# A change to a kernel

A Trainium2 kernel in raw Bass. Each change is traced through the code before it is run; then its result is given, and at the end why.

## The inputs

From the reference program:

~~~python
D_MODEL = 2048
BATCH = 1
SEQ = 512
DEPTH = 1
DEC_BATCH = 8
DEC_SEQ = 8
PAST_LEN = 1024
PAGE_SIZE = 128
MIX_WIDTH = D_MODEL
GLA_WIDTH = MIX_WIDTH // 2
SWA_WIDTH = MIX_WIDTH - GLA_WIDTH
GLA_HEADS = 4
GLA_DK = (GLA_WIDTH // 2) // GLA_HEADS
GLA_DV = GLA_WIDTH // GLA_HEADS
GLA_GATE_RANK = 16
GLA_TAU = 16.0
GLA_CHUNK = 64
SWA_HEAD_DIM = 64
SWA_HEADS = SWA_WIDTH // SWA_HEAD_DIM
SWA_KV_HEADS = 2
SWA_GROUP = SWA_HEADS // SWA_KV_HEADS
WINDOW = 128
SWA_BLOCK = WINDOW
ROPE_THETA = 10000.0
PEER_N_KEYS = 128
PEER_EXPERTS = PEER_N_KEYS * PEER_N_KEYS
PEER_HEADS = 8
PEER_QDIM = 128
PEER_HALF = PEER_QDIM // 2
PEER_TOPK = 16
PEER_TOKEN_BLOCK = 128
EPS = 1e-6
NEG_INF = -1e30
PROJ_SPLITS = (GLA_HEADS * GLA_DK,
               GLA_HEADS * GLA_DK,
               GLA_WIDTH,
               GLA_WIDTH,
               GLA_GATE_RANK,
               SWA_WIDTH,
               SWA_KV_HEADS * SWA_HEAD_DIM,
               SWA_KV_HEADS * SWA_HEAD_DIM)
def setup_inputs(seed: int = 0) -> dict:
    key = jax.random.key(seed)
    ks = jax.random.split(key, 20)
    f = jnp.float32
    n = lambda i, shape, scale: jax.random.normal(ks[i], shape, f) * scale
    win_c = min(WINDOW, PAST_LEN)
    return {
        'x_prompt': n(0, (BATCH, SEQ, D_MODEL), 1.0),
        'x_sample': n(1, (DEC_BATCH, DEC_SEQ, D_MODEL), 1.0),
        'state_gla': n(2, (DEPTH, DEC_BATCH, GLA_HEADS, GLA_DK, GLA_DV), 0.5),
        'cache_win_k': n(3, (DEPTH, DEC_BATCH, win_c, SWA_KV_HEADS, SWA_HEAD_DIM), 1.0),
        'cache_win_v': n(4, (DEPTH, DEC_BATCH, win_c, SWA_KV_HEADS, SWA_HEAD_DIM), 1.0),
        'g_attn': 1.0 + n(5, (DEPTH, D_MODEL), 0.02),
        'w_in': n(6, (DEPTH, D_MODEL, PROJ_WIDTH), D_MODEL ** -0.5),
        'w_gate_up': n(7, (DEPTH, GLA_GATE_RANK, GLA_HEADS * GLA_DK), GLA_GATE_RANK ** -0.5),
        'b_gate': n(8, (DEPTH, GLA_HEADS * GLA_DK), 0.1),
        'g_gla_out': 1.0 + n(9, (DEPTH, GLA_DV), 0.02),
        'attn_sinks': n(10, (DEPTH, SWA_HEADS), 0.5),
        'w_out': n(11, (DEPTH, MIX_WIDTH, D_MODEL), MIX_WIDTH ** -0.5),
        'g_ffn': 1.0 + n(12, (DEPTH, D_MODEL), 0.02),
        'w_peer_q': n(13, (DEPTH, D_MODEL, PEER_HEADS * PEER_QDIM), D_MODEL ** -0.5),
        'peer_sub_keys': n(14, (DEPTH, PEER_HEADS, 2, PEER_N_KEYS, PEER_HALF), PEER_HALF ** -0.5),
        'peer_u': n(15, (DEPTH, PEER_EXPERTS, D_MODEL), D_MODEL ** -0.5),
        'peer_v': n(16, (DEPTH, PEER_EXPERTS, D_MODEL), PEER_HEADS ** -0.5),
        'g_final': 1.0 + n(17, (D_MODEL,), 0.02),
    }
def setup_inputs(seed=0):
    import zlib
    import numpy as np
    out = dict(_drawn_inputs(seed))
    spreads = {}
    factors = {'g_gla_out': 3.362, 'attn_sinks': 7.112, 'g_final': 7.967, 'g_ffn': 3.727}
    for name, (base, spread) in spreads.items():
        noise = np.random.default_rng([zlib.crc32(name.encode()), seed]).standard_normal(out[name].shape)
        drawn = base * np.exp(spread * noise) if base else spread * noise
        out[name] = __import__('jax').numpy.asarray(drawn.astype(out[name].dtype))
    for name, factor in factors.items():
        out[name] = (out[name] * factor).astype(out[name].dtype)
    return out
~~~

## The kernel

This version passes the check below. Parts that the changes do not touch are left out, as marked.

~~~python
from contextlib import ExitStack
import concourse.bass as bass
from concourse import mybir
ALU = mybir.AluOpType
ACT = mybir.ActivationFunctionType
AX_X = mybir.AxisListType.X
F32 = mybir.dt.float32
F32R = mybir.dt.float32r
U32 = mybir.dt.uint32
P = 128
D = 2048
KC = D // P
SEQ = 512
DEC_BATCH, DEC_SEQ = 8, 8
# ... lines 15 to 17 left out
TILES = 5
STRIDE = (TOKENS - P) // (TILES - 1)
W_IN_SLICES = 14
HALF = TOKENS // 2
HI, LO = 0, 1
# ... lines 23 to 27 left out
SWA_HEADS, HD, KV = 16, 64, 2
PAIRS = SWA_HEADS // 2
WINDOW = 128
# ... lines 31 to 39 left out
PROJ = SV0 + KV * HD
N_KEYS = 128
PHEADS = 8
TOPK = 16
# ... lines 44 to 47 left out
def stage(nc):
    ctx = ExitStack()
    sems = []
    def clear():
        nc.clear_and_free_semaphores(sems)
        nc.all_engine_barrier()
    ctx.callback(clear)
    def sb(name, shape, dt=F32):
        return ctx.enter_context(nc.sbuf_tensor(name, shape, dt))
    def sem(name):
        sems.append(nc.alloc_semaphore(name))
        return sems[-1]
    return ctx, sb, sem
# ... lines 61 to 71 left out
def product(pe, out, stationary, moving):
    for k in range(KC):
        for n, (a, b) in enumerate(PASSES):
            last = pe.matmul(out, stationary(a, k), moving(b, k), start=(k == 0 and n == 0),
                             stop=(k == KC - 1 and n == len(PASSES) - 1))
    return last
def norm_transpose(nc, c, name, src, gain, weights, first):
    ctx, sb, sem = stage(nc)
    with ctx:
        rows = sb(name + "_rows", [P, 2, D])
# ... lines 82 to 86 left out
        summed, meaned, rooted, inverted = (sem(name + "_" + s) for s in ("summed", "meaned", "rooted", "inverted"))
        scaled_ready, turned, moved, rounded, split = (
            sem(name + "_" + s) for s in ("scaled_ready", "turned", "moved", "rounded", "split"))
        first_here, first_rounded, first_split = (sem(name + "_first_" + s) for s in ("here", "rounded", "split"))
        const_here = sem(name + "_const_here")
        consts = [(c.ident, c.d.ident), (c.g_attn, c.d.g_attn), (c.g_ffn, c.d.g_ffn)]
        block = ctx.enter_context(nc.Block())
        raw, hi, lo = first
        @block.gpsimd
        def _(pool):
            pool.wait_ge(loaded[0], 16)
            pool.sem_inc(c.held, 1)
            pool.dma_start(raw[:, :, :], weights[0]).then_inc(first_here, 16)
            with pool.Fori(0, TILES - 1) as i:
                pool.wait_ge(first_rounded, i + 1)
                pool.sem_inc(c.held, 1)
                at = slice(None), bass.ds(i * 4, 4), slice(None)
                pool.tensor_tensor(lo[at], raw[at], hi[at].bitcast(F32), ALU.subtract).then_inc(first_split, 1)
        @block.sync
        def _(sp):
            def load(i, s, more):
                sp.wait_ge(scaled_ready, i + 1)
                sp.sem_inc(c.held, 1)
                sp.dma_start(rows[:, s, :], src[bass.ds(i * STRIDE, P), :]).then_inc(loaded[s], 16)
            each_tile(sp, load)
# ... lines 112 to 183 left out
    ctx, sb, sem = stage(nc)
    with ctx:
        slices, cols = weights.shape[0], weights.shape[3]
        raw = [first[0], sb(name + "_raw", [P, KC, cols])]
        w = [[first[1 + part], sb(name + tag, [P, KC, cols], F32R)] for part, tag in ((HI, "_hi"), (LO, "_lo"))]
        out = sb(name + "_out", [P, TILES, cols])
        raw_here = [sem(f"{name}_raw_here{s}") for s in range(2)]
        rounded, split = sem(name + "_rounded"), sem(name + "_split")
        stored, out_free = [[sem(f"{name}_{x}{t}") for t in range(TILES)] for x in ("stored", "out_free")]
        summed, moved = sem(name + "_summed"), sem(name + "_moved")
        block = ctx.enter_context(nc.Block())
        @block.sync
        def _(sp):
            def load(n, s, more):
                if more:
                    sp.wait_ge(split, n + 1)
                    sp.sem_inc(c.held, 1)
                    sp.dma_start(raw[1 - s][:, :, :], weights[bass.ds(n + 1, 1)].rearrange("a p k n -> (a p) k n")).then_inc(raw_here[1 - s], 16)
            in_pairs(sp, slices, load)
# ... lines 203 to 215 left out
        def _(act):
            def hi(n, s, more):
                if more:
                    act.wait_ge(raw_here[1 - s], n * 8 + (16 - 8 * s))
                    act.wait_ge(summed, n * TILES + 2 * TILES)
                    act.activation(w[HI][1 - s][:, :, :], raw[1 - s][:, :, :], ACT.Copy).then_inc(rounded, 1)
            in_pairs(act, slices, hi)
# ... lines 223 to 251 left out
    ctx, sb, sem = stage(nc)
    with ctx:
        raw = sb("mh_raw", [P, 2, KC, P])
# ... lines 255 to 262 left out
        rounded, split, summed, moved = sem("mh_rounded"), sem("mh_split"), sem("mh_summed"), sem("mh_moved")
        squared, tallied, cleared, whole = sem("mh_squared"), sem("mh_tallied"), sem("mh_cleared"), sem("mh_whole")
        meaned, rooted, inverted, scaled = sem("mh_meaned"), sem("mh_rooted"), sem("mh_inverted"), sem("mh_scaled")
        hi_ready, lo_ready, lo_too = sem("mh_hi_ready"), sem("mh_lo_ready"), sem("mh_lo_too")
        block = ctx.enter_context(nc.Block())
        first_here, first_rounded, first_split = (sem("mh_first_" + s) for s in ("here", "rounded", "split"))
        first_raw, first_hi, first_lo = first
# ... lines 270 to 275 left out
        def _(sp):
            def load(n, s, more):
                sp.wait_ge(split, n + 1)
                sp.sem_inc(c.held, 1)
                sp.dma_start(raw[:, s], c.d.w_out[bass.ds(n, 1)].rearrange("a p k n -> (a p) k n")).then_inc(here[s], 16)
                sp.sem_inc(c.held, 1)
                sp.dma_start(h_t[:, bass.ds(n, 1), :], c.d.x_t[:, bass.ds(n, 1), :]).then_inc(here[s], 16)
            in_pairs(sp, KC, load)
            sp.dma_start(first_raw[:, :, :], next_weights[0]).then_inc(first_here, 16)
# ... lines 285 to 315 left out
            def step(n, s, more):
                if more:
                    lo(n + 1, 1 - s)
                pool.wait_ge(squared, n + 1)
                pool.wait_ge(tallied, n + 2)
                pool.sem_inc(c.held, 1)
                pool.tensor_tensor(squares, squares, square[:, s, :], ALU.add).then_inc(tallied, 1)
# ... lines 323 to 332 left out
            def step(n, s, more):
                dve.wait_ge(here[s], n * 16 + 16 * (2 - s))
                for half in range(2):
                    dve.wait_ge(summed, n * 2 + (4 + half + 1))
                    dve.sem_inc(c.held, 1)
                    columns = h_t[:, bass.ds(n, 1), half * HALF:(half + 1) * HALF]
                    dve.tensor_tensor(columns, c.bank[:, 2 * s + half, 0:HALF].unsqueeze(1), columns, ALU.add).then_inc(moved, 1)
# ... lines 340 to 367 left out
            def step(n, s, more):
                pe.wait_ge(split, n + 3)
                for half in range(2):
                    pe.wait_ge(moved, n * 2 + (half + 1))
                    product(pe, c.bank[:, 2 * s + half, 0:HALF], lambda part, k: w[part][:, s, k, :],
                            lambda part, k: c.act[part][:, k, half * HALF:(half + 1) * HALF]).then_inc(summed, 1)
# ... lines 374 to 380 left out
def attend(nc, c, kind):
# ... lines 382 to 384 left out
    CL = GLA_CHUNK if prompt else DEC_SEQ
# ... lines 386 to 388 left out
    ctx, sb_, sem_ = stage(nc)
    per = {}
    def sb(name, shape, dt=F32):
        return sb_(kind + "_" + name, shape, dt)
    def sem(name, n=1):
        s = sem_(kind + "_" + name)
        per[id(s)] = n
        return s
    with ctx:
# ... lines 398 to 450 left out
        const_here = sem("const_here")
# ... lines 452 to 475 left out
        kept, stored = sem("kept", 3), sem("stored")
        new_here = sem("new_here", 32 * NB)
        old_here = sem("old_here", 16 * 5)
        first_ready = sem("first_ready")
        k2_ready = sem("k2_ready", NB)
        block = ctx.enter_context(nc.Block())
        b0, b2, b3, b7 = (c.bank[:, n, :] for n in (0, 2, 3, 7))
        def wait(eng, s, i, n=None):
# ... lines 484 to 543 left out
            def load(t, dst, src, here, first, end):
                at = bass.ds(t * P, P) if prompt else slice(SEQ, TOKENS)
                sp.sem_inc(c.held, 1)
                sp.dma_start(dst[0:T, first:end], src[at, first:end]).then_inc(here, 16)
# ... lines 548 to 893 left out
        def _(pe):
# ... lines 895 to 903 left out
            def linear_attention(i):
# ... lines 905 to 921 left out
                if prompt:
                    for n, bank in ((0, 4), (1, 0)):
                        rows = slice(n * CL, (n + 1) * CL)
# ... lines 925 to 958 left out
            def scores_of_keys(i):
# ... lines 960 to 967 left out
                if prompt:
# ... lines 969 to 974 left out
                    for h in range(SWA_HEADS):
# ... lines 976 to 978 left out
                        rows = slice(par * HD, (par + 1) * HD)
# ... lines 980 to 983 left out
                else:
# ... lines 985 to 998 left out
                    for b in range(NB):
                        n = b // 2
                        wait(pe, k_t_ready, i, b + 1)
                        for g in range(KV):
                            for par in range(2):
                                rows = slice(par * HD, (par + 1) * HD)
# ... lines 1005 to 1052 left out
            def body(i):
# ... lines 1054 to 1060 left out
                else:
                    linear_attention(i)
                    turn_linear(i)
                    scores_of_keys(i)
# ... lines 1065 to 1075 stand in the diff
        @block.sync
        def _(sp):
            def load(h, s, more):
                if more:
                    sp.wait_ge(split, h + 1)
                    sp.sem_inc(c.held, 1)
                    sp.dma_start(raw[1 - s][:, :, :], c.d.w_peer_q[bass.ds(h + 1, 1)].rearrange("a p k n -> (a p) k n")).then_inc(raw_here[1 - s], 16)
            in_pairs(sp, PHEADS, load)
        @block.scalar
        def _(act):
            def hi(h, s, more):
                if more:
                    act.wait_ge(raw_here[1 - s], h * 8 + (16 - 8 * s))
                    act.wait_ge(summed, h * 2 + 4)
                    act.activation(w[HI][1 - s][:, :, :], raw[1 - s][:, :, :], ACT.Copy).then_inc(rounded, 1)
            in_pairs(act, PHEADS, hi)
        @block.gpsimd
        def _(pool):
            def lo(h, s, more):
                if more:
                    pool.wait_ge(rounded, h + 1)
                    pool.tensor_tensor(w[LO][1 - s][:, :, :], raw[1 - s][:, :, :], w[HI][1 - s][:, :, :].bitcast(F32),
                                       ALU.subtract).then_inc(split, 1)
            in_pairs(pool, PHEADS, lo)
# ... lines 1100 to 1111 left out
        def _(pe):
            def products(h, s, more):
                pe.wait_ge(split, h + 2)
                for n in range(2):
                    pe.wait_ge(moved, h * 2 + (n + 1))
                    product(pe, c.bank[:, 2 * s + n, 0:HALF], lambda part, k: w[part][s][:, k, :],
                            lambda part, k: c.act[part][:, k, n * HALF:(n + 1) * HALF]).then_inc(summed, 1)
            pe.sem_inc(summed, 4)
            in_pairs(pe, PHEADS, products)
SPARSE = 2 * P
AHEAD = -(-N_KEYS * SPARSE // TOKENS)
# ... lines 1123 to 1145 stand in the diff
        rank = sb("rt_rank", [P, 2, SEL], U32)
        rankf = sb("rt_rankf", [P, 2, SEL])
        rank16 = sb("rt_rank16", [P, TOPK])
        number = sb("rt_number", [P, N_KEYS])
# ... lines 1150 to 1160 stand in the diff
        compared, summed, gated, tallied = (
            sem("rt_" + x) for x in ("compared", "summed", "gated", "tallied"))
# ... lines 1163 to 1203 stand in the diff
                act.wait_ge(scored, i + 1)
                act.activation(query[:, :, :], c.query_t[:, :, ROUTE_TILES[i]:ROUTE_TILES[i] + P], ACT.Copy).then_inc(query_ready, 1)
# ... lines 1206 to 1212 stand in the diff
            def u_hi(r, s, h):
                act.wait_ge(raw_here[s], r * 8 + 8 * (2 - s))
# ... lines 1215 to 1240 stand in the diff
                    scores(i + 1)
# ... lines 1242 to 1249 stand in the diff
                for h in range(2):
# ... lines 1251 to 1264 stand in the diff
            def steps(instructions):
                for make in instructions:
# ... lines 1267 to 1341 left out
            def keep(d):
                at = ROUTE_TILES[SPARSE_TILES + d] - SPARSE
                dve.wait_ge(turned, d + 1)
                dve.tensor_copy(c.picks_t[:, :, at:at + P],
# ... lines 1346 to 1352 stand in the diff
            dve.tensor_tensor(own[:, :], c.ident[:, :], number[:, :], ALU.mult).then_inc(token_ready, 1)
# ... lines 1354 to 1358 left out
            def turn(i):
# ... lines 1360 to 1364 left out
                if i < SPARSE_TILES:
                    addresses(i)
                else:
                    keep(i - SPARSE_TILES)
            pick_keys(0)
# ... lines 1370 to 1375 stand in the diff
                pe.wait_ge(query_ready, i + 1)
                pe.wait_ge(score_ready, i + 1)
                for h in range(PHEADS):
                    for half in range(2):
                        rows = slice(64 * half, 64 * half + 64)
# ... lines 1381 to 1384 left out
            def turn_picks(i):
                pe.wait_ge(gated, i + 1)
                pe.wait_ge(tallied, i * 2 + 2)
                if i > SPARSE_TILES:
                    pe.wait_ge(moved, i - SPARSE_TILES)
# ... lines 1390 to 1404 stand in the diff
            pe.sem_inc(hot_ready, 2)
            scores(0)
            rows(pe, 0, EARLY_ROWS, row)
# ... lines 1408 to 1511 stand in the diff
        fetched = sb("fetched", [P, 2, D])
        total = sb("total", [P, D])
        at = sb("at", [P, 2, 2 * FETCH], U32)
        hot_s = sb("hot_s", [P, FETCH])
        coef_s = sb("coef_s", [P, FETCH])
        u_here, v_here, fetched_here = [[sem(f"{x}_here{s}") for s in range(2)] for x in ("u", "v", "fetched")]
        g_here, hot_s_here, at_ready = sem("g_here"), sem("hot_s_here"), sem("at_ready")
        u_rounded, u_split, v_rounded, v_split = sem("u_rounded"), sem("u_split"), sem("v_rounded"), sem("v_split")
        dotted, hot_ready, weighed = sem("dotted"), sem("hot_ready"), sem("weighed")
# ... lines 1521 to 1523 left out
        block = ctx.enter_context(nc.Block())
        row_elements = sparse_hot(c).unsqueeze(1)
        def v_slot(part, s):
            return c.act[part][:, 8 * s:8 * s + 8, 0:SPARSE]
        def v_chunk(part, s, r, m):
            return c.act[part][:, 8 * s + 2 * r + m // 2, m % 2 * P:m % 2 * P + P]
        @block.sync
# ... lines 1531 to 1537 stand in the diff
                    "(r e) d -> e r d", e=P)).then_inc(v_here[s], 16)
            def load_gates(n):
# ... lines 1540 to 1551 stand in the diff
            load_gates(2)
            for n in range(6, 8):
                sp.wait_ge(u_split, n - 1)
                load_u(n, n % 2)
# ... lines 1556 to 1575 left out
        def _(pool):
# ... lines 1577 to 1602 left out
            def store(i):
                pool.wait_ge(taken, (i + 1) * SEL + 2)
                pool.dma_start(c.d.proj[i * P:(i + 1) * P, 0:D], total[:, :]).then_inc(total_stored, 16)
# ... lines 1606 to 1614 left out
            store(1)
            pool.wait_ge(total_stored, 32)
        @block.scalar
        def _(act):
# ... lines 1619 to 1625 stand in the diff
                act.activation(v_slot(HI, s), raw_v[:, s].rearrange("e r (a d) -> e (r a) d", d=SPARSE), ACT.Copy).then_inc(v_rounded, 1)
            def gelu(n, r):
                act.wait_ge(dotted, n + 3)
                act.activation(hot[:, r, :], c.bank[:, r % 2, 0:DENSE], ACT.Gelu).then_inc(hot_ready, 1)
            def coef_hi(b):
# ... lines 1631 to 1640 stand in the diff
            coef_hi(0)
            def turn(b, last):
                for q in range(ROWS):
                    if last < 2:
                        if q == 0:
                            act.wait_ge(coef_split, b + 1)
                        gelu(b * ROWS + (q + 4), q)
# ... lines 1648 to 1654 stand in the diff
                turn(b, 0)
            turn(BLOCKS - 2, 1)
            turn(BLOCKS - 1, 2)
        @block.vector
# ... lines 1659 to 1665 stand in the diff
                                  v_slot(HI, s).bitcast(F32), ALU.subtract).then_inc(v_split, 1)
            def weigh(n, r, loads):
                dve.wait_ge(hot_ready, n + 1)
                dve.wait_ge(g_here, loads)
                x = hot[:, r, :].rearrange("p (g t) -> p g t", t=GROUP)
                dve.tensor_tensor(x, x, gates[:, :, r % 2, :], ALU.mult).then_inc(weighed, 1)
# ... lines 1672 to 1686 left out
            def add(b, q, m):
                dve.wait_ge(mixed, b * (ROWS * CHUNKS) + (q * CHUNKS + m + 1 + CHUNKS))
                y = c.y_t[:, q * CHUNKS + m, :]
                dve.tensor_tensor(y, y, c.bank[:, 4 + m, 0:DENSE], ALU.add).then_inc(added, 1)
# ... lines 1691 to 1693 left out
            dve.sem_inc(coef_s_ready, 1)
# ... lines 1695 to 1702 stand in the diff
            weigh(3, 3, 32)
# ... lines 1704 to 1733 left out
        def _(pe):
            def dots(n, s, reused=True):
# ... lines 1736 to 1742 stand in the diff
                for m in range(CHUNKS):
                    pe.wait_ge(added, b * (ROWS * CHUNKS) + (q * CHUNKS + m + 1))
                    for r in range(ROWS):
                        for n, (a, z) in enumerate(PASSES):
                            last = pe.matmul(c.bank[:, 4 + m, 0:DENSE], v_chunk(a, q % 2, r, m), coef[z][:, r, :],
# ... lines 1748 to 1761 left out
def finish(nc, c):
    ctx, sb, sem = stage(nc)
    with ctx:
        h = sb("fi_h", [P, 2, KC, P])
        rows = sb("fi_rows", [P, SPARSE_TILES, D])
# ... lines 1767 to 1771 left out
        summed, meaned, rooted, inverted, scaled = (sem("fi_" + s) for s in ("summed", "meaned", "rooted", "inverted", "scaled"))
        h_here, stored = [[sem(f"fi_{x}{s}") for s in range(2)] for x in ("h_here", "stored")]
        block = ctx.enter_context(nc.Block())
# ... lines 1775 to 1779 left out
        def _(sp):
            sp.dma_start(rows[:, :, :], c.d.proj[0:SPARSE, 0:D].rearrange("(i p) d -> p i d", p=P)).then_inc(rows_here, 16)
            for i, at in enumerate(ROUTE_TILES):
                if i >= 2:
                    sp.wait_ge(turned, i - 1)
                sp.dma_start(h[:, i % 2], c.d.h_t[:, :, at:at + P]).then_inc(h_here[i % 2], 16)
        @block.gpsimd
        def _(pool):
            for i, at in enumerate(ROUTE_TILES):
                pool.wait_ge(scaled, i + 1)
                skip = ROUTE_TILES[i - 1] + P - at if i else 0
                pool.dma_start(c.d.y[at + skip:at + P, :], out[skip:P, i % 2, :]).then_inc(stored[i % 2], 16)
            for s in range(2):
                pool.wait_ge(stored[s], 16 * ((TILES + 1 - s) // 2))
# ... lines 1794 to 1846 left out
def build(nc, d):
    c = Chip()
    c.d = d
    with ExitStack() as ctx:
        c.bank = ctx.enter_context(nc.psum_tensor("bank", [P, 8, 512], F32))
# ... lines 1852 to 1855 left out
        c.held = ctx.enter_context(nc.semaphore("held"))
        c.table = ctx.enter_context(nc.sbuf_tensor("table", [P, SPARSE_TILES * BATCHES + 1, 2 * FETCH], U32))
        c.gate_s = ctx.enter_context(nc.sbuf_tensor("gate_s", [P, SPARSE_TILES * BATCHES, FETCH], F32))
        with ExitStack() as projection:
            first = [projection.enter_context(nc.sbuf_tensor("slice_" + name, [P, KC, PROJ // W_IN_SLICES], dt))
                     for name, dt in (("raw", F32), ("hi", F32R), ("lo", F32R))]
            norm_transpose(nc, c, "norm1", d.x, c.g_attn, d.w_in, first)
# ... lines 1863 to 1879 stand in the diff
    s, t = np.arange(T)[:, None], np.arange(T)[None, :]
# ... lines 1881 to 1893 left out
def _masks():
# ... lines 1895 to 1898 left out
    first = np.where(s >= WINDOW, later, masked)
# ... lines 1900 to 1902 left out
def kernel(**inputs):
# ... lines 1904 to 1915 left out
    def rows(v):
        return put(np.broadcast_to(v.reshape(1, -1), (P, v.size)))
    tri_p, suf_p, ind_p, inside_p, _ = _chunk_arrays(P, GLA_CHUNK)
    tri_s, suf_s, ind_s, inside_s, own = _chunk_arrays(SAMPLES, DEC_SEQ)
    first, later, sample = _masks()
    sinks = a["attn_sinks"][0]
    by_row = sinks.reshape(KV, PAIRS // KV, 2).transpose(0, 2, 1).reshape(-1)
    arrays = {
# ... lines 1924 to 1943 left out
    arrays = {k: put(v) for k, v in arrays.items()}
# ... lines 1945 to 1974 left out
~~~

## The check

Each version is built for the chip and then run in the instruction-level simulator with its race detector on. The run must end, and the outputs must be finite and agree with the reference within bounds. A version can fail by a data race, a semaphore race, a deadlock, NaN or inf, wrong values, a read of memory that it has not written, or a refusal by the build. The simulator fills memory that was never written with NaN and refuses most reads of bytes that still belong to an earlier tile.

## Change 1, to the kernel above

~~~diff
--- before.py
+++ after.py
@@ -1065,11 +1065,10 @@
                     turn_probs(i)
                 mix(i)
             loop(pe, body)
-def expert_queries(nc, c, first):
+def expert_queries(nc, c, slots):
     ctx, sb, sem = stage(nc)
     with ctx:
-        raw = [first[0], sb("pq_raw", [P, KC, P])]
-        w = [[first[1 + part], sb("pq" + tag, [P, KC, P], F32R)] for part, tag in ((HI, "_hi"), (LO, "_lo"))]
+        raw, w = [slot[0] for slot in slots], [[slot[1 + part] for slot in slots] for part in (HI, LO)]
         raw_here = [sem(f"pq_raw_here{s}") for s in range(2)]
         rounded, split, summed, moved = sem("pq_rounded"), sem("pq_split"), sem("pq_summed"), sem("pq_moved")
         block = ctx.enter_context(nc.Block())
@@ -1123,23 +1122,36 @@
 DENSE = TOKENS - SPARSE
 SPARSE_TILES = SPARSE // P
 ROUTE_TILES = (0, P, 2 * P, 3 * P, TOKENS - P)
-EARLY_ROWS = 12
-TILE_ROWS = 16
+EARLY_ROWS = 8
+TILE_ROWS = 12
 FETCH = 8
 BATCHES = SEL // FETCH
+GROUP = 64
+GROUPS = DENSE // GROUP
+STEP = 8
+GROUP_STEPS = GROUP // STEP
+GROUP_ROWS = 12
+LATE = EARLY_ROWS + TILES * TILE_ROWS
+FIRST_ROWS = 2
 def sparse_hot(c):
     return c.d.hot.rearrange("r e t -> (r e t)")[0:N_KEYS * P * SPARSE]
-def route(nc, c, slot0):
+def route(nc, c, raw, u):
     ctx, sb, sem = stage(nc)
     HP = 2 * PHEADS
     with ctx:
-        query = sb("rt_query", [P, PHEADS, P])
-        keys = sb("rt_keys", [P, PHEADS, N_KEYS])
-        score = sb("rt_score", [P, HP, N_KEYS])
+        space = sb("rt_space", [P, N_KEYS * GROUP])
+        out = space[:, :].rearrange("p (i t) -> p i t", t=GROUP)
+        query, keys = (space[:, n * PHEADS * P:(n + 1) * PHEADS * P].rearrange("p (h n) -> p h n", n=P) for n in range(2))
+        score, pair, hit = (space[:, n * HP * P:(n + 1) * HP * P] for n in range(1, 4))
+        score = score.rearrange("p (s n) -> p s n", n=N_KEYS)
+        pair = pair.rearrange("p (h n) -> p h n", h=PHEADS)
+        hits = [x.rearrange("p h (a b) -> p h a b", b=TOPK) for x in (pair, hit.rearrange("p (h n) -> p h n", h=PHEADS))]
+        second = c.query_t[:, :, :].rearrange("p h t -> p (h t)")[:, 0:2 * STEP * N_KEYS].rearrange(
+            "p (s t n) -> p s t n", s=2, t=STEP)
+        first = sb("rt_first", [P, 2, STEP, N_KEYS])
         top = sb("rt_top", [P, HP, TOPK])
         top_at = sb("rt_top_at", [P, HP, TOPK], U32)
         top_atf = sb("rt_top_atf", [P, 2, HP, TOPK])
-        pair = sb("rt_pair", [P, PHEADS, TOPK * TOPK])
         best = sb("rt_best", [P, PHEADS, TOPK])
         best_at = sb("rt_best_at", [P, PHEADS, TOPK], U32)
         weight = sb("rt_weight", [P, 2, PHEADS, TOPK])
@@ -1150,11 +1162,8 @@
         own = sb("rt_own", [P, N_KEYS])
         token = sb("rt_token", [P, SPARSE_TILES])
         expert = sb("rt_expert", [P, 2, SEL])
-        hits = [pair[:, :, :].rearrange("p h (a b) -> p h a b", b=TOPK), sb("rt_hit", [P, PHEADS, TOPK, TOPK])[:, :, :, :]]
         picks = sb("rt_picks", [P, 3, SEL])
         total = sb("rt_total", [P, 2, PHEADS])
-        raw = [slot0[0], sb("rt_raw", [P, KC, P])]
-        u = [[slot0[1 + part], sb("rt_u" + tag, [P, KC, P], F32R)] for part, tag in ((HI, "_hi"), (LO, "_lo"))]
         hot = sb("rt_hot", [P, 2, SPARSE])
         const_here, query_ready, scored, score_ready = sem("rt_const"), sem("rt_query_ready"), sem("rt_scored"), sem("rt_score_ready")
         found, shifted, exped = sem("rt_found"), sem("rt_shifted"), sem("rt_exped")
@@ -1163,41 +1172,54 @@
         turned, moved, tabled, token_ready = (sem("rt_" + x) for x in ("turned", "moved", "tabled", "token_ready"))
         keyed = sem("rt_keyed")
         raw_here, hot_stored = [[sem(f"rt_{x}{s}") for s in range(2)] for x in ("raw_here", "hot_stored")]
-        u_rounded, u_split, dotted, hot_ready = (
-            sem("rt_" + x) for x in ("u_rounded", "u_split", "dotted", "hot_ready"))
+        u_rounded, u_split_pool, u_split_dve, dotted, hot_ready = (
+            sem("rt_" + x) for x in ("u_rounded", "u_split_pool", "u_split_dve", "dotted", "hot_ready"))
+        first_ready, second_ready, arrayed, arrays_moved, gates_stored = (
+            sem("rt_" + x) for x in ("first_ready", "second_ready", "arrayed", "arrays_moved", "gates_stored"))
         block = ctx.enter_context(nc.Block())
         four = [P, PHEADS, TOPK, TOPK]
         halves = [slice(h * (KC // 2), (h + 1) * (KC // 2)) for h in range(2)]
         stored_hot = sparse_hot(c).rearrange("(r e t) -> r e t", e=P, t=SPARSE)
-        late = EARLY_ROWS + TILES * TILE_ROWS
-        def rows(eng, first, end, row):
-            with eng.Fori(first // 2, end // 2) as i:
-                for s in range(2):
-                    row(i * 2 + s, s, True)
-        def last_rows(eng, row):
-            rows(eng, late, N_KEYS - 2, row)
-            for s in range(2):
-                row(N_KEYS - 2 + s, s, False)
-        def rows_of(eng, i, row):
+        def rows(eng, begin, end, row):
+            with eng.Fori(begin // 4, end // 4) as i:
+                for s in range(4):
+                    row(i * 4 + s, s % 2)
+        def tile_rows(eng, i, row):
             rows(eng, EARLY_ROWS + i * TILE_ROWS, EARLY_ROWS + (i + 1) * TILE_ROWS, row)
+        def group_rows(eng, row):
+            with eng.Fori(0, GROUPS - 1) as g:
+                for j in range(GROUP_ROWS):
+                    row(g, j, g * GROUP_ROWS + (LATE + j), j % 2, False)
+            for j in range(GROUP_ROWS):
+                row(GROUPS - 1, j, N_KEYS - GROUP_ROWS + j, j % 2, True)
         @block.sync
         def _(sp):
-            def load(r, s):
-                sp.wait_ge(u_split, r * 2 + 2)
+            def load(row, r, s):
                 sp.sem_inc(c.held, 1)
-                sp.dma_start(raw[s][:, :, :], c.d.u_t[bass.ds(r, 1)].rearrange("a p k e -> (a p) k e")).then_inc(raw_here[s], 16)
-            def row(r, s, more):
-                if more:
-                    load(r + 2, s)
-            sp.dma_start(keys[:, :, :], c.d.sub_keys).then_inc(const_here, 16)
+                sp.dma_start(raw[s][:, :, :], c.d.u_t[bass.ds(row, 1)].rearrange("a p k e -> (a p) k e")).then_inc(raw_here[s], 16)
+            def row(r, s):
+                sp.wait_ge(u_split_pool, r * 2 + 2)
+                load(r + 2, r + 2, s)
+            def group_row(g, j, r, s, last):
+                sp.wait_ge(u_split_dve, r * 2 + (2 - 2 * LATE))
+                if last and j >= GROUP_ROWS - 2:
+                    load(r + 2 - N_KEYS, r + 2, s)
+                else:
+                    load(r + 2, r + 2, s)
+                if j == GROUP_STEPS:
+                    sp.wait_ge(arrays_moved, g * GROUP_STEPS + (GROUP_STEPS + 2))
+                    sp.sem_inc(c.held, 1)
+                    sp.dma_start(c.d.gates[bass.ds(g, 1)].rearrange("a j i t -> (a j) i t"), out).then_inc(gates_stored, 16)
+            sp.dma_start(keys, c.d.sub_keys).then_inc(const_here, 16)
             sp.dma_start(rank16[:, :], c.d.rank16).then_inc(const_here, 16)
             sp.dma_start(number[:, :], c.d.number).then_inc(const_here, 16)
-            load(0, 0)
-            load(1, 1)
-            rows(sp, 0, late, row)
-            last_rows(sp, row)
+            load(0, 0, 0)
+            load(1, 1, 1)
+            rows(sp, 0, LATE, row)
+            group_rows(sp, group_row)
             for s in range(2):
                 sp.wait_ge(hot_stored[s], 8 * N_KEYS + 16)
+            sp.wait_ge(gates_stored, 16 * GROUPS + 16)
         @block.scalar
         def _(act):
             def queries(i):
@@ -1206,7 +1228,7 @@
             def scores(i):
                 act.wait_ge(scored, i + 2)
                 act.wait_ge(keyed, i + 1)
-                act.activation(score[:, :, :], c.bank[:, 0:4, :].rearrange("p b (s n) -> p (b s) n", n=N_KEYS), ACT.Copy).then_inc(score_ready, 1)
+                act.activation(score, c.bank[:, 0:4, :].rearrange("p b (s n) -> p (b s) n", n=N_KEYS), ACT.Copy).then_inc(score_ready, 1)
             def exps(i):
                 act.wait_ge(shifted, i + 3)
                 act.activation(weight[:, i % 2, :, :], weight[:, i % 2, :, :], ACT.Exp).then_inc(exped, 1)
@@ -1215,26 +1237,36 @@
                 act.wait_ge(dotted, r * 2 + (h + 1))
                 act.sem_inc(c.held, 1)
                 act.activation(u[HI][s][:, halves[h], :], raw[s][:, halves[h], :], ACT.Copy).then_inc(u_rounded, 1)
-            def row(r, s, more):
-                if more:
-                    u_hi(r + 2, s, 0)
+            def row(r, s):
+                u_hi(r + 2, s, 0)
                 act.wait_ge(hot_stored[s], r * 8 + 8 * (2 - s))
                 act.wait_ge(dotted, r * 2 + 6)
                 act.sem_inc(c.held, 1)
                 act.activation(hot[:, s, :], c.bank[:, 5 + s, 0:SPARSE], ACT.Gelu).then_inc(hot_ready, 1)
-                if more:
-                    u_hi(r + 2, s, 1)
+                u_hi(r + 2, s, 1)
                 act.wait_ge(hot_ready, r + 3)
                 act.sem_inc(c.held, 1)
                 act.dma_start(stored_hot[bass.ds(r, 1)].rearrange("a e t -> (a e) t"), hot[:, s, :]).then_inc(hot_stored[s], 16)
+            def move_arrays(g, q):
+                if q == 0:
+                    act.wait_ge(gates_stored, g * 16 + 16)
+                act.wait_ge(arrayed, g * GROUP_STEPS + (q + 3))
+                act.sem_inc(c.held, 1)
+                b = 2 * (q % 2)
+                act.activation(out[:, :, q * STEP:(q + 1) * STEP],
+                               c.bank[:, b:b + 2, :].rearrange("p b (t i) -> p i (b t)", i=N_KEYS), ACT.Copy).then_inc(arrays_moved, 1)
+            def group_row(g, j, r, s, last):
+                if 1 <= j <= GROUP_STEPS:
+                    move_arrays(g, j - 1)
+                row(r, s)
             act.sem_inc(score_ready, 1)
             queries(0)
-            u_hi(0, 0, 0)
-            u_hi(0, 0, 1)
+            for n in range(2):
+                u_hi(0, 0, n)
             scores(0)
             queries(1)
-            u_hi(1, 1, 0)
-            u_hi(1, 1, 1)
+            for n in range(2):
+                u_hi(1, 1, n)
             rows(act, 0, EARLY_ROWS, row)
             for i in range(TILES):
                 if i < TILES - 1:
@@ -1242,8 +1274,8 @@
                 exps(i)
                 if i < TILES - 2:
                     queries(i + 2)
-                rows_of(act, i, row)
-            last_rows(act, row)
+                tile_rows(act, i, row)
+            group_rows(act, group_row)
         @block.gpsimd
         def _(pool):
             def u_lo(r, s):
@@ -1251,14 +1283,17 @@
                     pool.wait_ge(u_rounded, r * 2 + (h + 1))
                     pool.sem_inc(c.held, 1)
                     at = slice(None), halves[h], slice(None)
-                    pool.tensor_tensor(u[LO][s][at], raw[s][at], u[HI][s][at].bitcast(F32), ALU.subtract).then_inc(u_split, 1)
-            def row(r, s, more):
-                if more:
-                    u_lo(r + 2, s)
-            u_lo(0, 0)
-            u_lo(1, 1)
-            rows(pool, 0, late, row)
-            last_rows(pool, row)
+                    pool.tensor_tensor(u[LO][s][at], raw[s][at], u[HI][s][at].bitcast(F32), ALU.subtract).then_inc(u_split_pool, 1)
+            rows(pool, 0, LATE, u_lo)
+            for n in range(GROUPS * GROUP_STEPS):
+                if n % (P // STEP) == 0:
+                    pool.wait_ge(moved, min(n // (P // STEP) + 1, TILES - SPARSE_TILES))
+                pool.wait_ge(arrayed, n + 1)
+                for t in range(STEP):
+                    at = n * STEP + t
+                    last = pool.tensor_scalar(first[:, n % 2, t, :], number[:, :], c.picks_t[:, 0, at:at + 1], c.picks_t[:, 2, at:at + 1],
+                                              ALU.is_equal, ALU.mult)
+                last.then_inc(first_ready, 1)
         @block.vector
         def _(dve):
             n_steps = [0]
@@ -1346,7 +1381,11 @@
                                 c.bank[:, 4, 0:3 * P].rearrange("p (a t) -> p a t", a=3)).then_inc(moved, 1)
             dve.sem_inc(shifted, 2)
             dve.sem_inc(keyed, 1)
-            dve.sem_inc(u_split, 4)
+            dve.sem_inc(u_split_pool, 4)
+            dve.sem_inc(u_split_dve, 4)
+            dve.sem_inc(arrayed, 2)
+            dve.sem_inc(arrays_moved, 2)
+            dve.sem_inc(gates_stored, 16)
             for s in range(2):
                 dve.sem_inc(hot_stored[s], 16)
             dve.wait_ge(const_here, 48)
@@ -1370,6 +1409,25 @@
             pick_sums(0)
             for i in range(TILES):
                 turn(i)
+            def u_lo(r, s):
+                for h in range(2):
+                    dve.wait_ge(u_rounded, r * 2 + (h + 1))
+                    dve.sem_inc(c.held, 1)
+                    at = slice(None), halves[h], slice(None)
+                    dve.tensor_tensor(u[LO][s][at], raw[s][at], u[HI][s][at].bitcast(F32), ALU.subtract).then_inc(u_split_dve, 1)
+            wide = [P, STEP, N_KEYS]
+            def group_row(g, j, r, s, last):
+                u_lo(r, s)
+                if j < GROUP_STEPS:
+                    dve.wait_ge(arrayed, g * GROUP_STEPS + (j + 1))
+                    dve.sem_inc(c.held, 1)
+                    dve.tensor_tensor(second[:, j % 2], number[:, :].unsqueeze(1).broadcast_to(wide),
+                                      c.picks_t[:, 1, bass.ds(g * GROUP + j * STEP, STEP)].unsqueeze(2).broadcast_to(wide),
+                                      ALU.is_equal).then_inc(second_ready, 1)
+            dve.wait_ge(moved, TILES - SPARSE_TILES)
+            group_rows(dve, group_row)
+            for n in range(FIRST_ROWS):
+                u_lo(N_KEYS + n, n)
         @block.tensor
         def _(pe):
             def scores(i):
@@ -1390,15 +1448,27 @@
                 for n in range(3):
                     last = pe.transpose(c.bank[:, 4, n * P:(n + 1) * P], picks[:, n, :], c.ident[:, :])
                 last.then_inc(turned, 1)
-            def row(r, s, more):
+            def dots(r, s, split, before):
                 pe.wait_ge(hot_ready, r + 1)
                 for h in range(2):
-                    pe.wait_ge(u_split, r * 2 + (h + 5))
+                    pe.wait_ge(split, r * 2 + (h + 5 - 2 * before))
                     for k in range(KC)[halves[h]]:
                         for n, (a, b) in enumerate(PASSES):
                             last = pe.matmul(c.bank[:, 5 + s, 0:SPARSE], u[a][s][:, k, :], c.act[b][:, k, 0:SPARSE],
                                              start=(k == 0 and n == 0), stop=(k == KC - 1 and n == len(PASSES) - 1))
                     last.then_inc(dotted, 1)
+            def row(r, s):
+                dots(r, s, u_split_pool, 0)
+            def group_row(g, j, r, s, final):
+                dots(r, s, u_split_dve, LATE)
+                if j < GROUP_STEPS:
+                    pe.wait_ge(second_ready, g * GROUP_STEPS + (j + 1))
+                    pe.wait_ge(first_ready, g * GROUP_STEPS + (j + 1))
+                    pe.wait_ge(arrays_moved, g * GROUP_STEPS + (j + 1))
+                    for t in range(STEP):
+                        last = pe.matmul(c.bank[:, j % 2 * 2 + t // 4, t % 4 * P:(t % 4 + 1) * P], second[:, j % 2, t, :], first[:, j % 2, t, :],
+                                         start=True, stop=True)
+                    last.then_inc(arrayed, 1)
             pe.wait_ge(const_here, 48)
             pe.sem_inc(scored, 1)
             pe.sem_inc(dotted, 4)
@@ -1408,104 +1478,19 @@
             for i in range(TILES):
                 if i < TILES - 1:
                     scores(i + 1)
-                rows_of(pe, i, row)
+                tile_rows(pe, i, row)
                 if i >= SPARSE_TILES:
                     turn_picks(i)
-            last_rows(pe, row)
-GROUP = 64
-GROUPS = DENSE // GROUP
-STEP = 8
-ROW_SLOTS = 4
-def gate_arrays(nc, c):
-    ctx, sb, sem = stage(nc)
-    GROUP_STEPS = GROUP // STEP
-    with ctx:
-        number = sb("ga_number", [P, N_KEYS])
-        second = c.query_t[:, :, :].rearrange("p h t -> p (h t)")[:, 0:ROW_SLOTS * STEP * N_KEYS].rearrange(
-            "p (s t n) -> p s t n", s=ROW_SLOTS, t=STEP)
-        first = sb("ga_first", [P, ROW_SLOTS, STEP, N_KEYS])
-        out = sb("ga_out", [P, 2, N_KEYS, GROUP])
-        number_here, summed, moved = sem("ga_number_here"), sem("ga_summed"), sem("ga_moved")
-        first_there, second_ready, first_ready = sem("ga_first_there"), sem("ga_second_ready"), sem("ga_first_ready")
-        stored, slot_free = [sem(f"ga_stored{s}") for s in range(2)], sem("ga_slot_free")
-        block = ctx.enter_context(nc.Block())
-        wide = [P, STEP, N_KEYS]
-        def each_step(eng, step):
-            with eng.Fori(0, DENSE // (ROW_SLOTS * STEP)) as i:
-                for s in range(ROW_SLOTS):
-                    step(i * ROW_SLOTS + s, s)
-        def of_tokens(which, n):
-            return c.picks_t[:, which, bass.ds(n * STEP, STEP)].unsqueeze(2).broadcast_to(wide)
-        @block.sync
-        def _(sp):
-            sp.dma_start(number[:, :], c.d.number).then_inc(number_here, 16)
-            def store(g, s):
-                sp.wait_ge(moved, g * GROUP_STEPS + (GROUP_STEPS + 2))
-                sp.sem_inc(c.held, 1)
-                sp.dma_start(c.d.gates[bass.ds(g, 1)].rearrange("a j i t -> (a j) i t"), out[:, s, :, :]).then_inc(stored[s], 16)
-                sp.wait_ge(stored[s], g * 8 + 8 * (2 - s))
-                sp.sem_inc(slot_free, 1)
-            with sp.Fori(0, GROUPS // 2) as i:
-                for s in range(2):
-                    store(i * 2 + s, s)
-            if GROUPS % 2:
-                store(GROUPS - 1, 0)
-        @block.vector
-        def _(dve):
-            def rows(n, s):
-                dve.wait_ge(summed, n + 1)
-                dve.sem_inc(c.held, 1)
-                every = number[:, :].unsqueeze(1).broadcast_to(wide)
-                dve.tensor_tensor(first[:, s], every, of_tokens(0, n), ALU.is_equal).then_inc(first_there, 1)
-                dve.tensor_tensor(second[:, s], every, of_tokens(1, n), ALU.is_equal).then_inc(second_ready, 1)
-            dve.wait_ge(number_here, 16)
-            each_step(dve, rows)
-        @block.gpsimd
-        def _(pool):
-            def gate(n, s):
-                pool.wait_ge(first_there, n + 1)
-                pool.sem_inc(c.held, 1)
-                pool.tensor_tensor(first[:, s], first[:, s], of_tokens(2, n), ALU.mult).then_inc(first_ready, 1)
-            each_step(pool, gate)
-        @block.tensor
-        def _(pe):
-            def arrays(n, s):
-                pe.wait_ge(second_ready, n + 1)
-                pe.wait_ge(first_ready, n + 1)
-                pe.wait_ge(moved, n + 1)
-                for t in range(STEP):
-                    last = pe.matmul(c.bank[:, s % 2 * 2 + t // 4, t % 4 * P:(t % 4 + 1) * P], second[:, s, t, :], first[:, s, t, :],
-                                     start=True, stop=True)
-                last.then_inc(summed, 1)
-            pe.sem_inc(summed, ROW_SLOTS)
-            each_step(pe, arrays)
-        @block.scalar
-        def _(act):
-            act.sem_inc(moved, 2)
-            act.sem_inc(slot_free, 2)
-            def group(g, s):
-                act.wait_ge(slot_free, g + 1)
-                for q in range(GROUP_STEPS):
-                    act.wait_ge(summed, g * GROUP_STEPS + (q + 1 + ROW_SLOTS))
-                    b = 2 * (q % 2)
-                    act.activation(out[:, s, :, q * STEP:(q + 1) * STEP],
-                                   c.bank[:, b:b + 2, :].rearrange("p b (t i) -> p i (b t)", i=N_KEYS), ACT.Copy).then_inc(moved, 1)
-            with act.Fori(0, GROUPS // 2) as i:
-                for s in range(2):
-                    group(i * 2 + s, s)
-            if GROUPS % 2:
-                group(GROUPS - 1, 0)
+            group_rows(pe, group_row)
 ROWS = 4
 BLOCKS = N_KEYS // ROWS
 COLS = D // ROWS
 CHUNKS = COLS // P
 SPARSE_BLOCKS = BLOCKS // SPARSE_TILES
-def experts(nc, c):
+def experts(nc, c, raw_u, u):
     ctx, sb, sem = stage(nc)
     with ctx:
-        raw_u = sb("raw_u", [P, 2, KC, P])
         raw_v = sb("raw_v", [P, 2, ROWS, COLS])
-        u = [sb("u" + part, [P, 2, KC, P], F32R) for part in ("_hi", "_lo")]
         gates = sb("gates", [P, GROUPS, 2, GROUP])
         hot = sb("hot", [P, ROWS, DENSE])
         coef = [sb("coef" + part, [P, ROWS, DENSE], F32R) for part in ("_hi", "_lo")]
@@ -1531,7 +1516,7 @@
         def _(sp):
             def load_u(n, s):
                 sp.sem_inc(c.held, 1)
-                sp.dma_start(raw_u[:, s], c.d.u_t[bass.ds(n, 1)].rearrange("a p k e -> (a p) k e")).then_inc(u_here[s], 16)
+                sp.dma_start(raw_u[s][:, :, :], c.d.u_t[bass.ds(n, 1)].rearrange("a p k e -> (a p) k e")).then_inc(u_here[s], 16)
             def load_v(b, q, s):
                 sp.sem_inc(c.held, 1)
                 sp.dma_start(raw_v[:, s], c.d.v[bass.ds(b * (ROWS * P), ROWS * P), q * COLS:(q + 1) * COLS].rearrange(
@@ -1540,12 +1525,12 @@
                 sp.sem_inc(c.held, 1)
                 sp.dma_start(gates[:, :, :, :].rearrange("j g i t -> j g (i t)"),
                              c.d.gates[:, :, bass.ds(n, 2), :].rearrange("g j i t -> j g (i t)")).then_inc(g_here, 16)
-            load_u(0, 0)
-            load_u(1, 1)
+            for n in range(2, 4):
+                load_u(n, n % 2)
             load_gates(0)
             load_v(0, 0, 0)
             load_v(0, 1, 1)
-            for n in range(2, 6):
+            for n in range(4, 6):
                 sp.wait_ge(u_split, n - 1)
                 load_u(n, n % 2)
             sp.wait_ge(weighed, 2)
@@ -1619,7 +1604,7 @@
             def u_hi(n, s, uses):
                 act.wait_ge(u_here[s], uses)
                 act.wait_ge(dotted, n + 1)
-                act.activation(u[HI][:, s], raw_u[:, s], ACT.Copy).then_inc(u_rounded, 1)
+                act.activation(u[HI][s][:, :, :], raw_u[s][:, :, :], ACT.Copy).then_inc(u_rounded, 1)
             def v_hi(n, s, uses):
                 act.wait_ge(v_here[s], uses)
                 act.wait_ge(mixed, n * CHUNKS)
@@ -1631,10 +1616,9 @@
                 act.wait_ge(weighed, b * ROWS + ROWS)
                 act.wait_ge(mixed, b * (ROWS * CHUNKS) + CHUNKS)
                 act.activation(coef[HI][:, :, :], hot[:, :, :], ACT.Copy).then_inc(coef_rounded, 1)
-            u_hi(0, 0, 16)
-            u_hi(1, 1, 16)
+            act.sem_inc(u_rounded, FIRST_ROWS)
             for n in range(4):
-                u_hi(n + 2, n % 2, 16 * (n // 2 + 2))
+                u_hi(n + 2, n % 2, 16 * (n // 2 + 1))
                 gelu(n, n)
             act.wait_ge(v_here[0], 16)
             act.activation(v_slot(HI, 0), raw_v[:, 0].rearrange("e r (a d) -> e (r a) d", d=SPARSE), ACT.Copy).then_inc(v_rounded, 1)
@@ -1648,7 +1632,7 @@
                     if not (last == 2 and q == 3):
                         v_hi(b * ROWS + (q + 1), (q + 1) % 2, b * 32 + (16 * ((q + 1) // 2) + 16))
                     if not (last == 2 or (last == 1 and q >= 2)):
-                        u_hi(b * ROWS + (q + 6), q % 2, b * 32 + (16 * ((q + 6) // 2) + 16))
+                        u_hi(b * ROWS + (q + 6), q % 2, b * 32 + 16 * ((q + 6) // 2))
                 if last < 2:
                     coef_hi(b + 1)
             with act.Fori(0, BLOCKS - 2) as b:
@@ -1659,7 +1643,7 @@
         def _(dve):
             def u_lo(n, s):
                 dve.wait_ge(u_rounded, n + 1)
-                dve.tensor_tensor(u[LO][:, s], raw_u[:, s], u[HI][:, s].bitcast(F32), ALU.subtract).then_inc(u_split, 1)
+                dve.tensor_tensor(u[LO][s][:, :, :], raw_u[s][:, :, :], u[HI][s][:, :, :].bitcast(F32), ALU.subtract).then_inc(u_split, 1)
             def v_lo(n, s):
                 dve.wait_ge(v_rounded, n + 1)
                 dve.tensor_tensor(v_slot(LO, s), raw_v[:, s].rearrange("e r (a d) -> e (r a) d", d=SPARSE),
@@ -1695,8 +1679,8 @@
             dve.sem_inc(dotted, 2)
             dve.memset(c.y_t[:, :, :], 0.0).then_inc(cleared, 1)
             dve.memset(total[:, :], 0.0).then_inc(cleared, 1)
-            for n in range(3):
-                u_lo(n, n % 2)
+            dve.sem_inc(u_split, FIRST_ROWS)
+            u_lo(2, 0)
             for n in range(3):
                 weigh(n, n, 16 * (n // 2) + 16)
                 u_lo(n + 3, (n + 3) % 2)
@@ -1736,7 +1720,7 @@
                 pe.wait_ge(u_split, n + 1)
                 if reused:
                     pe.wait_ge(hot_ready, n - 1)
-                product(pe, c.bank[:, s, 0:DENSE], lambda part, k: u[part][:, s, k, :],
+                product(pe, c.bank[:, s, 0:DENSE], lambda part, k: u[part][s][:, k, :],
                         lambda part, k: c.act[part][:, k, SPARSE:TOKENS]).then_inc(dotted, 1)
             def outputs(b, q):
                 pe.wait_ge(v_split, b * ROWS + (q + 1))
@@ -1863,17 +1847,19 @@
             project(nc, c, "proj", d.w_in, first, d.proj)
         attend(nc, c, "prompt")
         attend(nc, c, "sample")
+        slots = [[ctx.enter_context(nc.sbuf_tensor("first_" + name, [P, KC, P], dt))
+                  for name, dt in (("raw", F32), ("hi", F32R), ("lo", F32R))]]
+        merge_heads(nc, c, d.w_peer_q, slots[0])
+        slots.append([ctx.enter_context(nc.sbuf_tensor("other_" + name, [P, KC, P], dt))
+                      for name, dt in (("raw", F32), ("hi", F32R), ("lo", F32R))])
+        raw, u = [slot[0] for slot in slots], [[slot[1 + part] for slot in slots] for part in (HI, LO)]
         with ExitStack() as routing:
-            first = [routing.enter_context(nc.sbuf_tensor("first_" + name, [P, KC, P], dt))
-                     for name, dt in (("raw", F32), ("hi", F32R), ("lo", F32R))]
-            merge_heads(nc, c, d.w_peer_q, first)
             c.query_t = routing.enter_context(nc.sbuf_tensor("query_t", [P, PHEADS, TOKENS], F32))
-            expert_queries(nc, c, first)
+            expert_queries(nc, c, slots)
             c.picks_t = routing.enter_context(nc.sbuf_tensor("picks_t", [P, 3, DENSE], F32))
-            route(nc, c, first)
-            gate_arrays(nc, c)
+            route(nc, c, raw, u)
         c.y_t = ctx.enter_context(nc.sbuf_tensor("y_t", [P, KC, DENSE], F32))
-        experts(nc, c)
+        experts(nc, c, raw, u)
         finish(nc, c)
 def _chunk_arrays(T, CL):
     import numpy as np
~~~

### Trace

1. The diff, hunk by hunk.
 - `expert_queries` takes `slots` and drops its own `pq_raw`, `pq_hi` and `pq_lo`.
 - The constants become EARLY_ROWS 8, TILE_ROWS 12, GROUP_ROWS 12, LATE = 8 + 5·12 = 68, FIRST_ROWS 2.
 - In `route`, query, keys, score, pair and hit become parts of `rt_space`, which later serves as `out`. `second` lies over `query_t`, and `first` is new.
 - `u_split` becomes `u_split_pool` and `u_split_dve`; `arrayed`, `arrays_moved`, `gates_stored`, `first_ready` and `second_ready` are new.
 - The row loops step by 4, and `group_rows` runs the last 60 rows.
 - SP `load` loses its wait, which moves into `row` and `group_row`. SP also stores gates.
 - ACT gains `move_arrays`; Pool splits rows 0 to 67 and then builds `first`; DVE splits rows 68 on and builds `second`; PE adds array matmuls in banks 0 to 3.
 - `gate_arrays` is removed.
 - `experts` takes `raw_u` and `u` with rows 0 and 1 already prepared.
 - `build` keeps both slots in the outer context.

2. Row coverage. TOKENS = 512 + 64 = 576, DENSE = 320, GROUPS = 5. The early rows are 0..7, the tile blocks begin at 8, 20, 32, 44, 56 and end at 68, all multiples of 4. The groups cover 68 + 5·12 = 128. The last group's `N_KEYS - GROUP_ROWS + j` starts at 116 = 4·12 + 68, which is consistent.

3. `expert_queries`: raw[0], raw[1] and w[HI/LO][0/1] keep shape [P, KC, P]. Row 0 still comes from `merge_heads` in `slots[0]`, and slot 1 is written by the load before it is read. Only the owner of slot 1 changes.

4. Does `rt_space` overlap itself? PHEADS·P = 1024, so query is 0..1023 and keys 1024..2047. HP·P = 2048, so score, pair and hit are 2048..4095, 4096..6143 and 6144..8191. The tensor holds 128·64 = 8192 elements, so the parts are disjoint. `out` overwrites them only after `arrayed` reaches 3, which needs `second_ready` from DVE after all its `turn(i)` calls and `moved` ≥ 3. PE's readers of query and keys also precede that in PE order and in the data chain.

5. SP loads in `route`. The old `load(r, s)` did `sp.wait_ge(u_split, r * 2 + 2)` where r was the row being loaded, and `row(r)` called `load(r + 2, s)`. The effective threshold at loop row r was 2(r+2)+2 = 2r+6. The new `row` is `sp.wait_ge(u_split_pool, r * 2 + 2)` followed by `load(r + 2, r + 2, s)`, with r now the loop row. Is the four made up in the initial value?

6. DVE still does `dve.sem_inc(u_split_pool, 4)`. Pool adds 2 per row through `u_lo`, so row r is fully split at 4 + 2(r+1) = 2r+6. PE confirms this base: `r * 2 + (h + 5 - 2 * before)` with before 0 waits for 5 and 6 at row 0, meaning 4 plus one or two splits. Hence SP's 2r+2 is met two uses too early.

7. Run by hand. `load(0, 0, 0)` issues a DMA to raw[0] and `load(1, 1, 1)` one to raw[1]. At r = 0 the wait is for 2, and DVE's seed of 4 meets it without any split, so row 2's DMA goes to raw[0]. At r = 1 the wait is for 4, again met by the seed, and row 3's DMA goes to raw[1]. At r = 2 the wait is for 6, which is row 0 split; row 4 then goes to raw[0], where row 2 should still be in use.

8. Does anything else hold row 2's DMA behind row 0's readers? `load` itself now contains only `sp.sem_inc(c.held, 1)` and the DMA. The only earlier SP instructions are constant loads and the first two loads, none waited for. ACT's `act.wait_ge(raw_here[s], r * 8 + 8 * (2 - s))` waits for 16 before reading raw[0] for row 0, and Pool then reads raw[0] for `u_lo(0, 0)`. Neither signals SP before the second write is issued. The Trainium skill's DMA page says two DMAs on the same queue are not ordered in completion, and names a wait on the completion semaphore as the ordering to use. So DMA 0 and DMA 2 both write the 8 KiB per partition of raw[0] unordered, and DMA 2 also races with ACT's and Pool's reads.

9. The same lines also put two transfers on `raw_here[0]` in flight, so the wait for 16 can be met by a mixture of increments. That same DMA page warns of this sharing. It is a consequence of the same early issue; the overlapping write is issued before ACT's wait on the mixture is used.

10. Late rows: `sp.wait_ge(u_split_dve, r * 2 + (2 - 2 * LATE))` gives 2 at r = 68, and the seed `dve.sem_inc(u_split_dve, 4)` meets it, while PE there waits for 5. The fault repeats in every group.

11. Array slots. `arrayed` is seeded 2; step n waits for n+1, so step 2 waits for 3, step 0's matmuls. `first[:, n % 2]` and `second[:, j % 2]` are therefore free, the group size 8 being even. `arrays_moved` is likewise seeded 2, so bank pair 0/1 is reused at step 2 only when 3 is reached, and banks 5 and 6 of the dots are separate. Pool's `tensor_scalar` works on SBUF with two fp32 pointer scalars, within the rules given.

12. Does the gates store cycle? It waits for g·8+10 = 2 + 8(g+1), all moves of group g, which ACT issues at j = 1..8. SP's loads for j up to 8 precede it, and ACT's row 8 comes after its move 7, so no circle appears. ACT's next group waits for g·16+16, covering the earlier store; the end wait of 96 = 16 + 5·16 matches.

13. Removed `gate_arrays`: its number load is replaced by the `rt_number` already there, its `slot_free` and `stored` waits by `gates_stored`, and the final barrier by that of `route`.

14. `experts`: rows 0 and 1 arrive through `load(r + 2 - N_KEYS, r + 2, s)` at rows 126 and 127, ACT's `u_hi(128..129)` and DVE's closing `u_lo`. Seeds of 2 on `u_rounded` and `u_split` stand for them. Row 2 needs 16·(0+1) = 16 on `u_here[0]`; row 6 is that slot's third load, 48 = 16·(6//2). The shift of 16 is right.

15. Weighing: the deciding fault is the load threshold 2r+2 against a seed of 4, wrong from loop row 0 and on every schedule, since nothing holds DMA 2 back. The mixed semaphore count and stale weights follow from it. The forecast is a data race on raw[0] reported at the second load.

Verdict before the run: it fails with a data race (chance of passing: 4 in 100).

### Result

The version failed with a data race.

~~~text
RaceCondition: Single-core race (core 0)
WRITE(first_raw) without proper synchronization with prior op WRITE(first_raw) that updates rt_raw_here0 to 16, but this WRITE only waited on rt_raw_here0 >= 0 since its last clear or decrement (14 increments before that are not counted). Both are SDMA packets (numbered per (queue, engine) ring, over the whole run, in the order their producers registered them): prior is packets on HWDGE queue of SP (qSPDynamicHW) engines 0,1,2,3,4,5,6,7,8,9,10,11,12,13,14,15 (#113 on engine 0); current is packets on HWDGE queue of SP (qSPDynamicHW) engines 0,1,2,3,4,5,6,7,8,9,10,11,12,13,14,15 (#115 on engine  [cut]
Prior Instruction I-4972 :  SP DMACopy out=[dt.float32@first_raw_set:[[2048, 128], [1, 2048]]] in=[dt.float32@in_u_t_set:[[2048, 128], [1, 2048]]] queue=qSPDynamicHW mode=Copy oob_is_err=True cce_op=AluOpType.bypass single_packet=False ant_dge_precooked=True  update:S[rt_raw_here0]+=16
Current Instruction I-4994 :  SP DMACopy out=[dt.float32@first_raw_set:[[2048, 128], [1, 2048]], R64[SP_bcreg0_lo:SP_bcreg0_hi]] in=[dt.float32@in_u_t_set:R[SP_tmp_4992][[2048, 128], [1, 2048]], R64[SP_bcreg0_lo:SP_bcreg0_hi]] queue=qSPDynamicHW mode=Copy oob_is_err=True cce_op=AluOpType.bypass single_packet=False ant_dge_precooked=True  update:S[rt_raw_here0]+=16
~~~

## Trying a fix

Steps 6 to 8 found it: I-4972 fills `first_raw` for row 0, and I-4994 for row 2 waited on `rt_raw_here0 >= 0` only. Step 10 names the same slip for `u_split_dve`. Each wait must also count its seed of 4.

~~~diff
--- before.py
+++ after.py
@@ -1199,8 +1199,8 @@
                 sp.dma_start(raw[s][:, :, :], c.d.u_t[bass.ds(row, 1)].rearrange("a p k e -> (a p) k e")).then_inc(raw_here[s], 16)
             def row(r, s):
-                sp.wait_ge(u_split_pool, r * 2 + 2)
+                sp.wait_ge(u_split_pool, r * 2 + 6)
                 load(r + 2, r + 2, s)
             def group_row(g, j, r, s, last):
-                sp.wait_ge(u_split_dve, r * 2 + (2 - 2 * LATE))
+                sp.wait_ge(u_split_dve, r * 2 + (6 - 2 * LATE))
                 if last and j >= GROUP_ROWS - 2:
                     load(r + 2 - N_KEYS, r + 2, s)
~~~

Row 2's DMA now waits for 6, the seed plus both halves of row 0, which follow ACT's wait on the first DMA. Row 68 asks for 6 and row 127 for 124 = 4 + 2 * 60, so the totals are reachable. Each load still precedes the gates store in SP order, so no circle is seen. The main risk is a fault in the array steps or `experts` that the first race hid. Chance of passing: 83 in 100.

The patched version passed the check.

The pass confirms that waits for 6 at row 0 and at row 68 close the reported race and leave no fault that the check sees; it was not run on a chip. Both changed lines ran together, so neither is proven alone. The patch cures the fault and gives up no part of the change. The forecast's "Each load still precedes the gates store in SP order" is false: the loads at j = 9 to 11 follow their group's store.

## Why change 1 failed

The deciding rule comes from the code: SP may overwrite `raw[s]` only after the row held there has been split, and with the seed row r is fully split at 2r+6. In the kernel before the change, `load` waited for `r * 2 + 2` with r the row being loaded, which is 2r+6 for the loop row.

A chip could be harmed too. By the Trainium skill's DMA page, DMAs on one queue are not ordered in their writes, so row 0 and row 2 could mix in raw[0].

The trace in hindsight. The verdict before the first run was right. Steps 5 to 8 decided it.

Step 6's "two uses too early" is false for the slot: 2r+2 is the count at which row r-2 is split, so the wait is two rows short, which is one use of `raw[s]`.

Step 10's second site, 2 against the seed of 4 at r = 68, is real by the count, though no run reported it; the patched version changes that line too. The pass also settles, for the simulator, the doubts closed in steps 4 and 11 to 14.

To carry over. When a semaphore wait moves from a helper indexed by the row being loaded into a caller indexed by the row being consumed, recompute the threshold in the new index and test its first trips against the semaphore's seed.
